# A change to a kernel

A Trainium2 kernel in raw Bass. Each change is traced through the code before it is run; then its result is given, and at the end why.

## The inputs

From the reference program:

~~~python
D_MODEL = 1024
BATCH = 1
SEQ = 512
DEPTH = 1
N_MEM = 256
ROPE_THETA = 500000.0
Q_BLOCK = 128
NEG_INF = -1e30
LN_EPS = 1e-5
RMS_EPS = 1e-6
DIFF_HEADS = 4
DIFF_QK_DIM = 64
DIFF_V_DIM = 128
DIFF_ROT_DIM = DIFF_QK_DIM // 4
MLA_HEADS = 4
MLA_Q_RANK = 256
MLA_KV_RANK = 128
MLA_NOPE_DIM = 128
MLA_ROPE_DIM = 64
MLA_V_DIM = 128
MIX_WIDTH = DIFF_HEADS * DIFF_V_DIM + MLA_HEADS * MLA_V_DIM
DIFF_Q_COLS = DIFF_HEADS * 2 * DIFF_QK_DIM
DIFF_K_COLS = DIFF_HEADS * 2 * DIFF_QK_DIM
DIFF_V_COLS = DIFF_HEADS * DIFF_V_DIM
IN_COLS = DIFF_Q_COLS + DIFF_K_COLS + DIFF_V_COLS + MLA_Q_RANK + MLA_KV_RANK + MLA_ROPE_DIM
IN_SPLITS = (DIFF_Q_COLS,
             DIFF_Q_COLS + DIFF_K_COLS,
             DIFF_Q_COLS + DIFF_K_COLS + DIFF_V_COLS,
             DIFF_Q_COLS + DIFF_K_COLS + DIFF_V_COLS + MLA_Q_RANK,
             DIFF_Q_COLS + DIFF_K_COLS + DIFF_V_COLS + MLA_Q_RANK + MLA_KV_RANK)
MEM_HEADS = 4
MEM_HEAD_DIM = 128
N_EXPERTS = 64
TOP_K = 8
~~~

The reference program's inputs, by name, type and shape:

~~~text
x: float32 [1, 512, 1024]
mem: float32 [1, 256, 1024]
positions: int32 [1, 512]
w_in: float32 [1, 1024, 1984]
lam_q1: float32 [1, 64]
lam_k1: float32 [1, 64]
lam_q2: float32 [1, 64]
lam_k2: float32 [1, 64]
diff_subln_g: float32 [1, 128]
mla_q_norm_g: float32 [1, 256]
mla_w_uq: float32 [1, 256, 768]
mla_kv_norm_g: float32 [1, 128]
mla_w_ukv: float32 [1, 128, 1024]
mla_out_norm_g: float32 [1, 128]
w_o: float32 [1, 1024, 1024]
ln1_g: float32 [1, 1024]
ln1_b: float32 [1, 1024]
mem_w_q: float32 [1, 1024, 512]
mem_w_k: float32 [1, 1024, 512]
mem_w_v: float32 [1, 1024, 512]
mem_w_o: float32 [1, 512, 1024]
ln2_g: float32 [1, 1024]
ln2_b: float32 [1, 1024]
router_w: float32 [1, 1024, 64]
router_bias: float32 [1, 64]
exp_w_gate: float32 [1, 64, 1024, 256]
exp_w_up: float32 [1, 64, 1024, 256]
exp_w_down: float32 [1, 64, 256, 1024]
sh_w_gate: float32 [1, 1024, 256]
sh_w_up: float32 [1, 1024, 256]
sh_w_down: float32 [1, 256, 1024]
ln3_g: float32 [1, 1024]
ln3_b: float32 [1, 1024]
~~~

## The kernel

This version passes the check below. Parts that the changes do not touch are left out, as marked.

~~~python
import math
from contextlib import ExitStack
import concourse.bass as bass
import numpy as np
from concourse import mybir
F32 = mybir.dt.float32
BF16 = mybir.dt.bfloat16
I32 = mybir.dt.int32
U32 = mybir.dt.uint32
ALU = mybir.AluOpType
ACT = mybir.ActivationFunctionType
AX = mybir.AxisListType
# ... lines 13 to 50 left out
LAST_TURNS = 3
EXTRA_TURNS = MAX_EXTRA // 3
# ... lines 53 to 64 left out
PLAIN = [whole(0), whole(1), halves(2, 3)]
SPLIT = [halves(0, 1), halves(2, 3)]
ROUNDS = 3
FIXED_TURNS = [SPLIT, SPLIT] + ROUNDS * [LONG, PLAIN, PLAIN] + [LONG]
FINAL_TURNS = [SPLIT]
LAST0 = len(FIXED_TURNS)
FIXED_ITEMS = [(k, parts) for k, items in enumerate(FIXED_TURNS) for parts in items]
LAST_ITEMS = [(0, parts) for parts in PLAIN]
FINAL_ITEMS = [(k, parts) for k, items in enumerate(FINAL_TURNS) for parts in items]
N_LAST = len(LAST_ITEMS)
N_FINAL = len(FINAL_ITEMS)
LAST_ITEM0 = len(FIXED_ITEMS)
EXTRA_COL = LAST_ITEM0 + LAST_TURNS * N_LAST
FINAL_COL = EXTRA_COL + MAX_EXTRA
LIST_COLS = FINAL_COL + N_FINAL
EXTRA_ROW = LAST0 - 1 + LAST_TURNS
FINAL_ROW = EXTRA_ROW + EXTRA_TURNS
FETCH_ROWS = FINAL_ROW + len(FINAL_TURNS)
# ... lines 83 to 98 left out
def build(nc, x, mem, positions, w_in, lam_q1, lam_k1, lam_q2, lam_k2, diff_subln_g, mla_q_norm_g,
# ... lines 100 to 103 left out
    y_rows = nc.dram_tensor("y_rows", (SEQ * TOP_K, D), F32, kind="Internal").ap()
    ctx = ExitStack()
    with ctx:
# ... lines 107 to 244 left out
        FIXED_FILLS = 4 * LAST0 // PLACES + 1
        assert 4 * LAST0 % PLACES == 0
# ... lines 247 to 255 left out
        def buffer(turn, w):
            return (4 * turn + w) % PLACES if isinstance(turn, int) and turn < LAST0 else w
        def fill(turn, w):
            return (4 * turn + w) // PLACES + 1 if isinstance(turn, int) and turn < LAST0 else turn - (LAST0 - FIXED_FILLS)
# ... lines 260 to 307 left out
        y_free = [sem(f"y_free{i}") for i in range(3)]
# ... lines 309 to 434 left out
        def last_start(k):
            return k * N_LAST + LAST_ITEM0
# ... lines 437 to 444 left out
        def last_uses(k, b):
            return k * (N_LAST // 3) + (LAST_ITEM0 + b) // 3
# ... lines 447 to 450 left out
                              ).then_inc(gate_in[b], 16)
                return
            eng.dma_start(SLOTS[b][0][:, 0, :, :], exp_w_gate[0, e, :, :].rearrange("e (p c) n -> (e p) c n", c=NC)
                          ).then_inc(gate_in[b], 16)
        def up_weights(eng, b, e):
            if b == BESIDE:
                for i, at in enumerate((slice(0, 6), slice(6, NC))):
                    eng.dma_start(BESIDE_UP[i], exp_w_up[0, e, :, :].rearrange("e (p c) n -> (e p) c n", c=NC)[:, at, :]
                                  ).then_inc(up_in[b], 16)
                return
            eng.dma_start(SLOTS[b][0][:, 1, :, :], exp_w_up[0, e, :, :].rearrange("e (p c) n -> (e p) c n", c=NC)
                          ).then_inc(up_in[b], 16)
        def gate_up_weights(eng, b, e):
            gate_weights(eng, b, e)
            up_weights(eng, b, e)
        def down_weights(eng, b, e):
            eng.dma_start(SLOTS[b][1][:, :, :], exp_w_down[0, e, :, :].rearrange("e (p c) n -> (e p) c n", c=2)
                          ).then_inc(down_in[b], 16)
        @block.sync
        def _(sp):
            sp.dma_start(X[:, 0, :], x[0, 0:P, :]).then_inc(x_in[0], 16)
            rows = w_in[0, :, :].rearrange("(p c) n -> p c n", c=NC)
            for c in range(NC):
                sp.dma_start(WIN[:, c, :], rows[:, c, :]).then_inc(win_in[c], 16)
            def quarters(dst, src, s):
                for q in range(4):
                    sp.dma_start(dst[32 * q:32 * q + 32, :].rearrange("i (g n) -> i g n", g=4),
                                 src[:, q * 256:(q + 1) * 256].rearrange("(g i) n -> i g n", g=4)).then_inc(s, 16)
            sp.dma_start(X[:, 1, :], x[0, P:2 * P, :]).then_inc(x_in[1], 16)
            for t in range(2, NT):
                quarters(X[:, t, :], x[0, t * P:(t + 1) * P, :], x_in[t])
            for m in range(2):
                quarters(MEMX[:, m, :], mem[0, m * P:(m + 1) * P, :], mem_in)
            for w, dst in ((mem_w_k, WK), (mem_w_v, WV)):
                sp.dma_start(dst, w[0, :, :].rearrange("(p c) n -> p c n", c=NC)).then_inc(wkv_in, 16)
            sp.dma_start(WUQ, mla_w_uq[0, :, :].rearrange("(c p) n -> p c n", c=2)).then_inc(lat_in, 16)
            sp.dma_start(WUKV, mla_w_ukv[0, :, :]).then_inc(lat_in, 16)
            for t in range(2, NT):
                sp.wait_ge(x_turned, t - 1)
                sp.dma_start(X[:, t, :], x[0, t * P:(t + 1) * P, :]).then_inc(x_again, 16)
            sp.wait_ge(grp_done, len(FRONT))
            copied(sp, AT_GROUP[("qp", NT - 1)])
            for i, g in enumerate((ln1_g, ln1_b)):
                sp.dma_start(LN1[:, i, :], g[0:1, :].partition_broadcast(P)).then_inc(ln1_in, 16)
            sp.dma_start(WQ, mem_w_q[0, :, :].rearrange("(p c) n -> p c n", c=NC)).then_inc(wq_in, 16)
            out_rows = w_o[0, :, :].rearrange("(c p) n -> p c n", c=NC)
            sp.wait_ge(aux_done, JOB[("kmem", 1)] + 1)
            sp.dma_start(WO[:, 0:4, :], out_rows[:, 0:4, :]).then_inc(wo_in[0], 16)
            sp.wait_ge(aux_done, JOB[("vmem", 1)] + 1)
            sp.dma_start(WO[:, 4:8, :], out_rows[:, 4:8, :]).then_inc(wo_in[1], 16)
            sp.dma_start(WO2, mem_w_o[0, :, :].rearrange("(c p) n -> p c n", c=4)).then_inc(wo2_in, 16)
            for i, g in enumerate((ln2_g, ln2_b)):
                sp.dma_start(LN2[:, i, :], g[0:1, :].partition_broadcast(P)).then_inc(ln2_in, 16)
            sp.dma_start(RW[:, :, :], router_w[0, :, :].rearrange("(p c) n -> p c n", c=NC)).then_inc(rw_in, 16)
            sp.wait_ge(o_done, UNIT[("m", NT - 1, HD - 1)] + 1)
            gate_up_weights(sp, 0, slice(0, 1))
            down_weights(sp, 0, slice(0, 1))
            gate_up_weights(sp, 1, slice(1, 2))
            down_weights(sp, 1, slice(1, 2))
            sp.wait_ge(aux_done, JOB[("out", NT - 1, 1)] + 1)
            for g, w in enumerate((sh_w_gate, sh_w_up)):
                sp.dma_start(SHARED[0][:, g, :, :], w[0, :, :].rearrange("(p c) n -> p c n", c=NC)
                             ).then_inc(sh_in, 16)
            sp.dma_start(SHARED[1], sh_w_down[0, :, :].rearrange("(p c) n -> p c n", c=2)).then_inc(sh_in, 16)
            sp.wait_ge(aux_done, JOB[("out2", NT - 1, 1)] + 1)
            gate_up_weights(sp, 2, slice(2, 3))
            down_weights(sp, 2, slice(2, 3))
            sp.wait_ge(ln2_done, 2 * (NT - 1))
            sp.wait_ge(ln2_last, 1)
            gate_up_weights(sp, 3, slice(3, 4))
            down_weights(sp, 3, slice(3, 4))
            def expert(k, b):
                return bass.ds(sp.value_load(fetch_i[0:1, bass.ds(k, 1), b:b + 1].rearrange("p k b -> p (k b)"),
                                             min_val=0, max_val=N_EXP - 1), 1)
            def gate_up_done(s):
                sp.wait_ge(gu_done, s + (NT + 1))
            def rows_done(s):
                sp.wait_ge(down_done, s + (NT + 1))
            sp.wait_ge(ahead_ready, 1)
            e_ahead, e_beside = (bass.ds(sp.value_load(ahead_i[0:1, i:i + 1], min_val=0, max_val=N_EXP - 1), 1)
                                 for i in range(2))
            sp.wait_ge(aux_done, JOB[("logits", 1)] + 1)
            gate_weights(sp, BESIDE, e_beside)
            def stretch(s, items, turn):
                turns = [turn_no for turn_no, _ in items]
                e = None
                freed = []
                for b, (turn_no, parts) in enumerate(items):
                    if b == 0 or turns[b - 1] != turn_no:
                        e = [expert(turn(turn_no), w) for w in range(4)]
                    more = b + 1 < len(items) and items[b + 1] == items[b]
                    ours = [] if more else [(w, e[w]) for w in sorted({w for _, w in parts})]
                    if ours:
                        sp.wait_ge(gate_done, s + (b + 1))
                    for w, no in ours:
                        gate_weights(sp, w, no)
                    if ours:
                        gate_up_done(s + b)
                    for w, no in ours:
                        up_weights(sp, w, no)
                    if freed:
                        rows_done(s + (b - 1))
                    for w, no in freed:
                        down_weights(sp, w, no)
                    freed = ours
                rows_done(s + (len(items) - 1))
                for w, no in freed:
                    down_weights(sp, w, no)
            def first_refill():
                sp.wait_ge(fetch_ready, 1)
                ours = [(w, expert(0, w + 2)) for w in range(2)] + [(w, expert(1, w - 2)) for w in (2, 3)]
                for b in range(2):
                    sp.wait_ge(gate_done, b + 1)
                    for w, no in ours[2 * b:2 * b + 2]:
                        gate_weights(sp, w, no)
                    sp.wait_ge(gu_done, NT + b)
                    for w, no in ours[2 * b:2 * b + 2]:
                        up_weights(sp, w, no)
                up_weights(sp, BESIDE, e_beside)
                sp.wait_ge(gu_done, NT + 2)
                gate_up_weights(sp, AHEAD, e_ahead)
                for b in range(2):
                    sp.wait_ge(down_done, NT + b)
                    for w, no in ours[2 * b:2 * b + 2]:
                        down_weights(sp, w, no)
                sp.wait_ge(down_done, NT + 2)
                down_weights(sp, AHEAD, e_ahead)
                down_weights(sp, BESIDE, e_beside)
            def ring_stretch():
                first_refill()
                freed = []
                for b, (turn_no, parts) in enumerate(FIXED_ITEMS):
                    if b < 2:
                        continue
                    more = FIXED_ITEMS[b + 1:b + 2] == [(turn_no, parts)]
                    comes = [] if more else [4 * turn_no + w + PLACES for w in sorted({w for _, w in parts})]
                    ours = [(j % PLACES, expert(j // 4 - 1, j % 4)) for j in comes if j < 4 * (LAST0 + 1)]
                    if ours:
                        sp.wait_ge(gate_done, b + 1)
                    for w, no in ours:
                        gate_weights(sp, w, no)
                    if ours:
                        gate_up_done(b)
                    for w, no in ours:
                        up_weights(sp, w, no)
                    if freed:
                        rows_done(b - 1)
                    for w, no in freed:
                        down_weights(sp, w, no)
                    freed = ours
                assert not freed
            ring_stretch()
            sp.wait_ge(counts_ready, 1)
            n_before = sp.value_load(counts_i[0:1, 1:2], min_val=LAST_TURNS - 1, max_val=LAST_TURNS + EXTRA_TURNS - 1)
            with sp.Fori(0, n_before) as k:
                stretch(last_start(k), LAST_ITEMS, lambda i: k + LAST0)
            stretch(last_start(n_before), LAST_ITEMS, lambda i: FINAL_ROW)
            first = last_start(n_before) + 1
            rows = y_rows.rearrange("(k t p) d -> t p k d", k=TOP_K, t=NT)
            def written(b):
                sp.wait_ge(y_free[last_ring(b + 1)], (last_uses(n_before, b + 1) + 1) * 16)
            def read_back(q, t):
                sp.dma_start(PAIRS[q][t], rows[t][:, 2 * q:2 * q + 2, :]).then_inc(pair_in[q][t], 16)
            for b in (-2, -1, 0):
                written(b)
            read_back(3, 0)
            read_back(3, 1)
            sp.wait_ge(xt_dve, first + 2)
            read_back(3, 2)
            gate_up_done(first + 2)
            read_back(3, 3)
            written(1)
            rows_done(first + 2)
            for t in range(NT):
                read_back(2, t)
            written(2)
            read_back(1, 0)
            read_back(1, 1)
            written(3)
            read_back(0, 0)
            read_back(0, 1)
            for t in (2, 3):
                sp.wait_ge(added, DVE_TERMS.index((t - 2, 6)) + 1)
                read_back(1, t)
                read_back(0, t)
            for t in range(NT):
                for i in range(2):
                    if t in POOL_TILES:
                        sp.wait_ge(ln3_pool, 2 * POOL_TILES.index(t) + i + 1)
                    else:
                        sp.wait_ge(ln3_done, i + 1)
                    sp.dma_start(out[0, t * P:(t + 1) * P, i * 512:(i + 1) * 512], X[:, t, i * 512:(i + 1) * 512]
                                 ).then_inc(out_stored, 16)
            sp.wait_ge(out_stored, 32 * NT)
        @block.gpsimd
        def _(pool):
            step = Chain(pool, pool_step)
            step(pool.memset(ident[:, :], 0.0))
            step(pool.affine_select(out=ident[:, :], in_=ident[:, :], compare_op=ALU.not_equal, fill=1.0,
                                    base=0, pattern=[[-1, P]], channel_multiplier=1))
            pool.memset(half[:, :], -0.5).then_inc(const_ready, 1)
            step(pool.memset(identb[:, :], 0.0))
            step(pool.affine_select(out=identb[:, :], in_=identb[:, :], compare_op=ALU.not_equal, fill=1.0,
                                    base=0, pattern=[[-1, P]], channel_multiplier=1))
            step(pool.memset(maskb[:, :], 0.0))
            step(pool.affine_select(out=maskb[:, :], in_=maskb[:, :], compare_op=ALU.is_ge, fill=-1e30,
                                    base=0, pattern=[[-1, P]], channel_multiplier=1))
            step(pool.memset(beforeb[:, :], 1.0))
            step(pool.affine_select(out=beforeb[:, :], in_=beforeb[:, :], compare_op=ALU.is_gt, fill=0.0,
                                    base=0, pattern=[[1, P]], channel_multiplier=-1))
            step(pool.memset(onesb[:, :], 1.0))
            step(pool.memset(tri8[:, :, :], 1.0))
            step(pool.affine_select(out=tri8[:, :, :], in_=tri8[:, :, :], compare_op=ALU.is_gt, fill=0.0,
                                    base=0, pattern=[[1, N_GRP], [-1, N_GRP]], channel_multiplier=0))
            for lo in (0, N_EXP):
                step(pool.iota(iota_i[:, 0:N_EXP], pattern=[[1, N_EXP]], base=lo, channel_multiplier=0))
                step(pool.tensor_copy(e_row[:, lo:lo + N_EXP], iota_i[:, 0:N_EXP]))
            step(pool.iota(iota_i[:, 0:N_EXP], pattern=[[0, N_EXP]], base=0, channel_multiplier=1))
            for half_row in range(2):
                step(pool.tensor_copy(e_colb[:, half_row * N_EXP:(half_row + 1) * N_EXP], iota_i[0:N_EXP, 0:N_EXP]))
            step(pool.tensor_copy(token_col[:, :], iota_i[:, 0:1]))
            for t in range(NT):
                step(pool.tensor_copy(token_parts[:, t, 0:1], iota_i[:, 0:1]))
                step(pool.memset(token_parts[:, t, 1:2], float(t * P - 2 * SEQ)))
            step(pool.iota(iota_i[:, 0:NT * TOP_K].rearrange("p (t k) -> p t k", t=NT), pattern=[[P, NT], [SEQ, TOP_K]],
                           base=-NO_ROW, channel_multiplier=0))
            step(pool.tensor_copy(choice_row[:, :], iota_i[:, 0:NT * TOP_K]))
            step(pool.memset(ranked[:, 0:1], 1.0))
            step(pool.memset(ranked[0:FIRST, 0:1], 0.0))
            step(pool.tensor_scalar(ranked[:, 1:2], ranked[:, 0:1], 1.0, None, ALU.subtract))
            for q in range(4):
                pool.memset(quarter[32 * q:32 * q + 32, :], float(q)).then_inc(pool_step, 1)
                step.n += 1
            pool.wait_ge(pool_step, step.n)
            pool.nop().then_inc(const_ready, 1)
            def powers(names):
                for name in names:
                    n, cols = power(name)
                    pool.wait_ge(pow_asked, n + 1)
                    pool.tensor_tensor(cols, cols, half[:, 0:cols.shape[1]], ALU.pow).then_inc(pow_done, 1)
# ... lines 691 to 710 left out
            step(pool.tensor_copy(base_tab[:, :], iota_i[:, 0:N_EXP]))
            pool.nop().then_inc(tables_ready, 1)
            def ln_power(name):
                powers([name])
                if name in SHIFTS:
                    n, cols = power(name)
                    i, nm = shift(name)
                    pool.wait_ge(pow_done, n + 1)
                    pool.tensor_tensor(nm, nm, cols, ALU.mult).then_inc(shift_ready, 1)
            parts_done = 0
            def affine(name, t, i, rows, done):
                v = X[:, t, (i % 2) * 512:(i % 2) * 512 + 512]
                r = rows[:, i // 2, (i % 2) * 512:(i % 2) * 512 + 512]
                if i >= 2:
                    pool.wait_ge(ln_part, parts_done)
                    pool.tensor_tensor(v, v, r, ALU.add).then_inc(done, 1)
                else:
                    pool.tensor_tensor(v, v, r, ALU.mult).then_inc(ln_part, 1)
            for _, what, arg in EVENTS:
                if what == "values" and arg[0] == "m" and arg[2] == HD - 1:
                    powers([("mix", arg[1])])
                elif what in ("ln1_stats", "ln2_stats"):
                    ln_power((what[:3], arg))
                elif what in ("ln1_affine", "ln2_affine"):
                    t, i = arg
                    if i == 0 and what == "ln1_affine":
                        pool.wait_ge(aux_done, JOB[("hT", t, 1)] + 1)
                        pool.wait_ge(ln1_in, 32)
                    elif i == 0:
                        pool.wait_ge(ln2_z, t + 1)
                        pool.wait_ge(ln2_in, 32)
                    parts_done += i < 2
                    if what == "ln1_affine":
                        affine("ln1", t, i, LN1, ln1_done)
                    else:
                        affine("ln2", t, i, LN2, ln2_done)
                        if i == 3:
                            store_h2(t)
            pool.wait_ge(aux_done, JOB[("out2", NT - 1, 1)] + 1)
            store_h2(NT - 1)
            pool.tensor_copy(QUARTER1, ident[:, :].rearrange("p (g i) -> p g i", g=4).unsqueeze(2).to_broadcast([P, 4, 4, 32])
                             ).then_inc(quarters_ready, 1)
            pool.wait_ge(rank_done, 1)
            step(pool.memset(PF[:, 0:2048], 0.0))
            for t in range(NT):
                pool.wait_ge(h2_stored[t], 16)
            pool.wait_ge(first_ready, 1)
            last_token = pool.to_reg(SEQ - 1)
            for i in range(2):
                pool.indirect_dma_start(
                    out=XG_FIRST[i], out_offset=None, in_=h2_rows,
                    in_offset=bass.IndirectOffsetOnAxis(ap=first_rows[:, i:i + 1], axis=0),
                    bounds_check=last_token, oob_is_err=False).then_inc(first_in[i], 16)
            pool.wait_ge(lists_ready, 1)
            def gather(col, p):
                if isinstance(col, int):
                    at = [lists[:, g, col:col + 1] for g in range(4)]
                else:
                    pool.tensor_copy(idx_col[:, p, :], lists[:, :, bass.ds(col, 1)].rearrange("p g o -> p (g o)")
                                     ).then_inc(idx_ready, 1)
                    pool.wait_ge(idx_ready, 1)
                    pool.sem_clear(idx_ready)
                    at = [idx_col[:, p, g:g + 1] for g in range(4)]
                for g in range(4):
                    pool.indirect_dma_start(
                        out=XG[p][:, g * 256:(g + 1) * 256], out_offset=None,
                        in_=h2_rows.rearrange("t (q d) -> (t q) d", q=4),
                        in_offset=bass.IndirectOffsetOnAxis(ap=at[g], axis=0),
                        bounds_check=last_quarter, oob_is_err=False).then_inc(xg_in[p], 16)
            def scatter(s, col, p):
                copied = s + 1 if isinstance(s, int) and s < 2 else s + 2
                pool.wait_ge(y_act, copied)
                pool.wait_ge(y_dve, copied)
                if isinstance(col, int):
                    at = choices[:, col:col + 1]
                else:
                    pool.tensor_copy(to_col[:, p:p + 1], choices[:, bass.ds(col, 1)]).then_inc(to_ready, 1)
                    pool.wait_ge(to_ready, 1)
                    pool.sem_clear(to_ready)
                    at = to_col[:, p:p + 1]
                pool.indirect_dma_start(
                    out=y_rows, out_offset=bass.IndirectOffsetOnAxis(ap=at, axis=0),
                    in_=Y[p], in_offset=None,
                    bounds_check=last_row, oob_is_err=False).then_inc(y_free[p], 16)
            last_quarter = pool.to_reg(4 * SEQ - 1)
            last_row = pool.to_reg(SEQ * TOP_K - 1)
            gather(2, 2)
            pool.wait_ge(gu_done, NT + 2)
            gather(3, 0)
            scatter(0, 0, 0)
            gather(4, 1)
            scatter(1, 1, 1)
            def turned(i):
                pool.wait_ge(xt_dve, i)
            def stretch(s, n, at, first=0):
                for b in range(first, n):
                    turned(s + b)
                    if isinstance(s, int) and s + b == 2:
                        pool.wait_ge(gate_done, 3)
                    gather(s + (b + 3), at(b))
                    if b > first:
                        scatter(s + (b - 1), s + (b - 1), at(b - 1))
                scatter(s + (n - 1), s + (n - 1), at(n - 1))
            stretch(0, LAST_ITEM0, ring, first=2)
            pool.wait_ge(counts_ready, 1)
            n_before = pool.value_load(counts_i[0:1, 1:2], min_val=LAST_TURNS - 1, max_val=LAST_TURNS + EXTRA_TURNS - 1)
            with pool.Fori(0, n_before) as k:
                stretch(last_start(k), N_LAST, last_ring)
            s = last_start(n_before)
            final_col = pool.value_load(counts_i[0:1, 2:3], min_val=0, max_val=FINAL_COL)
            for b in range(N_LAST):
                turned(s + b)
                if b < N_FINAL:
                    gather(final_col + b, last_ring(b))
                if b:
                    scatter(s + (b - 1), s + (b - 1), last_ring(b - 1))
            scatter(s + (N_LAST - 1), s + (N_LAST - 1), last_ring(N_LAST - 1))
            for b in range(N_FINAL):
                scatter(s + (N_LAST + b), final_col + b, last_ring(b))
            def last_pass(t, i):
                h = slice(i * 512, (i + 1) * 512)
                pool.wait_ge(scaled, 2 * POOL_TILES.index(t) + i + 1)
                pool.tensor_tensor(X[:, t, h], ZC[t][:, h], LN3[:, 1, h], ALU.add).then_inc(ln3_pool, 1)
            for t in POOL_TILES:
                powers([("ln3", t)])
                for i in range(2):
                    last_pass(t, i)
            powers([("ln3", NT - 1)])
            pool.wait_ge(ln3_pool, 2 * len(POOL_TILES))
        @block.scalar
        def _(act):
            act.wait_ge(const_ready, 1)
            act.activation(spare[:, :], half[:, :], ACT.Copy)
            def small_loads():
                act.wait_ge(win_in[NC - 1], 16)
                with nc.allow_non_contiguous_dma(reason="a few hundred words"):
                    act.dma_start(pos_i[:, :], positions[0, :].rearrange("(t p) -> p t", p=P)).then_inc(small_in, 16)
                    for i, v in enumerate((lam_q1, lam_k1, lam_q2, lam_k2)):
                        act.dma_start(lam_in[:, i, :], v[0:1, :].partition_broadcast(P)).then_inc(small_in, 16)
                    act.dma_start(gcol[:, 0:2], mla_q_norm_g[0, :].rearrange("(c p) -> p c", p=P)).then_inc(small_in, 16)
                    for i, v in enumerate((mla_kv_norm_g, diff_subln_g, mla_out_norm_g)):
                        act.dma_start(gcol[:, 2 + i:3 + i], v[0, :].rearrange("(p c) -> p c", c=1)).then_inc(small_in, 16)
                for i, v in enumerate((ln1_g, ln1_b)):
                    act.dma_start(ln1_col[:, i, :], v[0, :].rearrange("(p c) -> p c", c=NC)).then_inc(ln1_col_in, 16)
                act.dma_start(rbias[:, :], router_bias[0:1, :].partition_broadcast(P)).then_inc(small_in, 16)
            def copy(dst, src, s, scale=1.0):
                act.activation(dst, src, ACT.Copy, scale=scale).then_inc(s, 1)
            def drain_group(j):
                act.wait_ge(grp_done, j + 1)
                front_dest(act, j, lambda dst, src, g: copy(dst, src, grp_act, 1.0 if g is None else g))
            def lam():
                act.wait_ge(lam_dots, 1)
                act.activation(lam_sc[:, 2:4], lam_sc[:, 0:2], ACT.Exp).then_inc(lam_exps, 1)
            for j in range(len(FRONT)):
                if not on_dve(j):
                    drain_group(j)
                if FRONT[j] == ("xT", 1, 0):
                    small_loads()
                if FRONT[j] == ("proj", 2, 1):
                    act.wait_ge(range_ready, 1)
                    act.activation(sinT[:, :, :], sinT[:, :, :], ACT.Sin).then_inc(trig_ready, 1)
                    act.activation(cosT[:, :, :], cosT[:, :, :], ACT.Sin).then_inc(trig_ready, 1)
                    lam()
            def exps(u):
                kind = UNITS[u][0]
                n = keys(u)
                scale = {"d": SCALE_D, "m": SCALE_M, "x": SCALE_X}[kind]
# ... lines 878 to 964 left out
            def y_copy(s, b, p, uses):
                act.wait_ge(down_done, s + (b + NT + 1))
                if not isinstance(uses, int) or uses:
                    act.wait_ge(y_free[p], uses * 16)
# ... lines 969 to 1000 left out
            def stretch(s, k, n, at, uses, first=0):
                for b in range(first, n):
                    if b > first:
                        ht_copy(s + (b + NT - 1), b - 1, lag(b - 1))
                    silu(s + (b + NT), b, lag(b))
                    if b == n - 1:
                        ht_copy(s + (b + NT), b, lag(b))
                    if b > first:
                        y_copy(s, b - 1, at(b - 1), uses(k, b - 1))
                y_copy(s, n - 1, at(n - 1), uses(k, n - 1))
            stretch(0, 0, LAST_ITEM0, ring, ring_uses, first=2)
            final_rows()
            n_short = act.value_load(counts_i[0:1, 0:1], min_val=LAST_TURNS, max_val=LAST_TURNS + EXTRA_TURNS)
            with act.Fori(0, n_short) as k:
                stretch(last_start(k), k, N_LAST, last_ring, last_uses)
            s = last_start(n_short)
# ... lines 1017 to 1033 left out
        def _(dve):
# ... lines 1035 to 1133 left out
            def turn(dst, src, s):
                dve.transpose(dst.rearrange("p c (g i) -> p g c i", g=4),
                              src.rearrange("p (g j c) -> p g c j", g=4, c=NC)).then_inc(s, 1)
            for j in range(len(FRONT)):
# ... lines 1138 to 1141 left out
                if FRONT[j] == ("proj", 3, 0):
                    for t in range(2, NT):
                        dve.wait_ge(x_in[t], 64)
                        turn(AT[:, :, t * P:(t + 1) * P], X[:, t, :], x_turned)
                if FRONT[j] == ("proj", 3, 2):
                    dve.wait_ge(mem_in, 128)
                    for m in range(2):
                        turn(MEMT[:, :, m * P:(m + 1) * P], MEMX[:, m, :], mem_turned)
# ... lines 1150 to 1418 left out
            last = fetch_i[:, LAST0 - 1:EXTRA_ROW, :]
            extra = fetch_i[:, EXTRA_ROW:FINAL_ROW, :]
            final = fetch_i[:, FINAL_ROW:FETCH_ROWS, :]
# ... lines 1422 to 1460 left out
            def y_copy(s, b, p, uses):
                dve.wait_ge(down_done, s + (b + NT + 1))
                if not isinstance(uses, int) or uses:
                    dve.wait_ge(y_free[p], uses * 16)
# ... lines 1465 to 1504 left out
            def stretch(s, k, n, at, uses, first=0):
                for b in range(first, n):
                    xg_transpose(s + (b + 1), at(b + 1), rows_loaded(k, b + 1, at, uses))
                    hidden(s + (b + NT), b, lag(b))
                    if b > first:
                        y_copy(s, b - 1, at(b - 1), uses(k, b - 1))
                    if isinstance(s, int) and 2 <= b <= NT + 1:
                        gate_of_choices(b - 2)
                    if isinstance(s, int) and 2 <= b - NT <= OWNERS + 1:
                        extra_owners(b - NT - 2)
                    if isinstance(s, int) and b == NT + OWNERS + 1:
                        item_counts()
                y_copy(s, n - 1, at(n - 1), uses(k, n - 1))
            stretch(0, 0, LAST_ITEM0, ring, ring_uses, first=2)
            n_short = dve.value_load(counts_i[0:1, 0:1], min_val=LAST_TURNS, max_val=LAST_TURNS + EXTRA_TURNS)
            with dve.Fori(0, n_short) as k:
                stretch(last_start(k), k, N_LAST, last_ring, last_uses)
            dve.wait_ge(y_act, 1)
            dve.wait_ge(y_dve, 1)
            s = last_start(n_short)
# ... lines 1525 to 1557 left out
        def _(pe):
# ... lines 1559 to 1895 left out
            def stretch(s, items, turn, at, overlap=True, first=0):
                n = len(items)
                parts = [[(r, buffer(turn(k), w)) for r, w in p] for k, p in items]
                def slots(b):
                    return sorted({w for _, w in items[b][1]})
                def rows_free(b):
                    for w in slots(b):
                        k = turn(items[b][0])
                        pe.wait_ge(down_in[buffer(k, w)], fill(k, w) * 16)
                    free = 1 if isinstance(s, int) and b < 2 else s + (b + 2 - lag(b))
                    pe.wait_ge(y_act, free)
                    pe.wait_ge(y_dve, free)
                    pe.wait_ge(ht_copied, s + (b + NT + 1))
                for b in range(first, n):
                    pe.wait_ge(xt_dve, s + b)
                    pe.wait_ge(h_ready, s + (b + NT + 1 - lag(b)))
                    for g, (arrived, done) in enumerate(((gate_in, gate_done), (up_in, gu_done))):
                        for w in slots(b):
                            k = turn(items[b][0])
                            loads = 2 if g == 1 and buffer(k, w) == BESIDE else 1
                            pe.wait_ge(arrived[buffer(k, w)], fill(k, w) * loads * 16)
                        for c in range(NC):
                            for r, w in parts[b]:
                                last = nc.tensor.matmul(banks[b % 2][r, g * F_EXP:(g + 1) * F_EXP], XGT[at(b)][:, c, r],
                                                        gate_up_chunk(w, g, c), start=(c == 0), stop=(c == NC - 1))
                        last.then_inc(done, 1)
                        if b > first and g == 0 and overlap:
                            h_transpose(s + (b + NT - 1), b - 1)
                    if not overlap:
                        h_transpose(s + (b + NT), b)
                        rows_free(b)
                        rows_half(0, b, parts[b])
                        rows_half(1, b, parts[b]).then_inc(down_done, 1)
                    elif b > first:
                        rows_free(b - 1)
                        for i in range(2):
                            last = rows_half(i, b - 1, parts[b - 1])
                            if b == n - 1 and i == 0:
                                h_transpose(s + (b + NT), b)
                        last.then_inc(down_done, 1)
                if not overlap:
                    return
                rows_free(n - 1)
                rows_half(0, n - 1, parts[n - 1])
                rows_half(1, n - 1, parts[n - 1]).then_inc(down_done, 1)
            stretch(0, FIXED_ITEMS, lambda i: i, ring, first=2)
            pe.wait_ge(counts_ready, 1)
            n_short = pe.value_load(counts_i[0:1, 0:1], min_val=LAST_TURNS, max_val=LAST_TURNS + EXTRA_TURNS)
            with pe.Fori(0, n_short) as k:
                stretch(last_start(k), LAST_ITEMS, lambda i: k + LAST0, last_ring)
            stretch(last_start(n_short), FINAL_ITEMS, lambda i: n_short + (LAST0 + i), last_ring, overlap=False)
            pe.wait_ge(diag_ready, len(PE_TERMS))
            pe.wait_ge(y_act, last_start(n_short) + (N_FINAL + 1))
            pe.wait_ge(y_dve, last_start(n_short) + (N_FINAL + 1))
# ... lines 1950 to 1994 left out
~~~

## The check

Each version is built for the chip and then run in the instruction-level simulator with its race detector on. The run must end, and the outputs must be finite and agree with the reference within bounds. A version can fail by a data race, a semaphore race, a deadlock, NaN or inf, wrong values, a read of memory that it has not written, or a refusal by the build. The simulator fills memory that was never written with NaN and refuses most reads of bytes that still belong to an earlier tile.

## Change 1, to the kernel above

~~~diff
--- before.py
+++ after.py
@@ -791,7 +791,7 @@
                 pool.indirect_dma_start(
                     out=y_rows, out_offset=bass.IndirectOffsetOnAxis(ap=at, axis=0),
                     in_=Y[p], in_offset=None,
-                    bounds_check=last_row, oob_is_err=False).then_inc(y_free[p], 16)
+                    bounds_check=last_row, oob_is_err=False, compute_op=ALU.add).then_inc(y_free[p], 16)
             last_quarter = pool.to_reg(4 * SEQ - 1)
             last_row = pool.to_reg(SEQ * TOP_K - 1)
             gather(2, 2)
~~~

### Trace

1. The diff has one hunk. In `scatter`, on the gpsimd queue, `compute_op=ALU.add` is added to the indirect DMA from `Y[p]` into `y_rows`. The index column, the bounds, `y_free[p]` and its increment of 16 stay. What changes is the access to the DRAM tensor `y_rows`: it was written, and now it is read, added to and written.

2. Is the operation legal on this queue? The call is `pool.indirect_dma_start(... out=y_rows ... in_=Y[p] ...)`. The Trainium skill, in "DMA: Bandwidth & Descriptors", ties per-element accumulation to descriptors generated in software on GpSimd, and it speaks of an indirect scatter with accumulate-add as a form that runs. `y_rows` lies in DRAM, and `Y[p]` is already the source of this DMA in the passing version, so PSUM, which a DMA cannot reach, is not involved. The destination is F32; the dtype of `Y` is in a left-out line. Nothing printed gives the build a ground for refusal.

3. Who writes `y_rows` before the first scatter? The tensor is `nc.dram_tensor("y_rows", (SEQ * TOP_K, D), F32, kind="Internal")`, 4096 rows of 1024 floats, 16 MiB. It is not an input, so no data arrives in it from outside. The printed uses are `out=y_rows` in `scatter`, and `rows = y_rows.rearrange(...)` on the sync queue, which `read_back` only reads. No printed line zeroes it.

4. Could the zero fill `step(pool.memset(PF[:, 0:2048], 0.0))` serve? It writes an on-chip region `PF`, and no printed DMA moves that region to `y_rows`. The printed gpsimd code from there to the first scatter has the `h2_stored` waits, two gathers into `XG_FIRST`, the gathers into `XG`, and then `scatter(0, 0, 0)`. Lines 691 to 710 and other ranges are left out; whether one of them stores to `y_rows` is not visible. The printed read-back gives no sign of a fill: it waits only on `y_free` and other progress semaphores, none of them for an initial store of this tensor.

5. First trip. `scatter(0, 0, 0)` waits for `y_act >= 1` and `y_dve >= 1`, takes `choices[:, 0:1]`, and issues the DMA. For each in-bounds index r the engine now fetches `y_rows[r, :]`, adds `Y[0]` and stores the sum. The fetched bytes have had no writer, so they hold the simulator's NaN fill. NaN plus a finite value is NaN, so row r becomes NaN.

6. Middle and last trips. `scatter(1, 1, 1)` and `scatter(s + (b - 1), ...)` do the same on other rows, down to the final ones with `final_col + b`. `choices` maps an item's lanes to (choice, token) rows: `choice_row` is built with steps `[P, NT]` and `[SEQ, TOP_K]`, so each pair has its own row among 4096. A row with one contribution is never first given a finite value by an earlier scatter. An accidental second visit would not help either, since NaN stays NaN under addition.

7. Do consecutive accumulates race? Scatter 1 carries no wait on `y_free[0]`, so two read-modify-writes may be in flight together. The skill warns that an accumulate beside another access of the same bytes can lose a write. With the distinct rows of step 6 the bytes differ; lanes without a row carry an index offset by `NO_ROW`, whose value is left out, and `bounds_check=last_row` with `oob_is_err=False` drops them if they exceed 4095. How widely the race detector marks an indirect destination is not shown, so a reported race remains possible but not established.

8. Is the NaN consumed? Sync waits in `written(b)` on `y_free`, and then `read_back(q, t)` loads all pairs q = 0 to 3 and all four tiles into `PAIRS`. Each token's eight rows enter the final sum, which leads to the third normalisation and to `out`. A multiplication by a gate weight would not clear NaN. So every token's output becomes NaN, unless the first undefined read is itself refused.

9. Semaphores and progress: each scatter still adds 16 to `y_free[p]`, so the waits `uses * 16` and `(last_uses(...) + 1) * 16` are met as before. No hang arises.

10. Ranking: the accumulate onto DRAM with no visible initial write comes first and touches every scattered row on every schedule. Its natural symptom is NaN carried through `PAIRS` to `out`; a refusal of the unwritten read is the near alternative, and a reported race between accumulates is weaker. The forecast is a failure by NaN.

Verdict before the run: it produces NaN or inf (chance of passing: 4 in 100).

### Result

The version produced NaN or inf.

~~~text
NonfiniteError: y_rows has 262144 nan elements, 100%
~~~

## Trying a fix

Steps 3, 5 and 8 found this fault. The message's 262144 elements fit one `read_back` of `y_rows`, 128 x 2 x 1024; its 100% says that every row fetched by one such load accumulated onto unwritten NaN. A zero fill must precede all scatters.

~~~diff
--- before.py
+++ after.py
@@ -503,4 +503,8 @@
                 sp.dma_start(LN2[:, i, :], g[0:1, :].partition_broadcast(P)).then_inc(ln2_in, 16)
             sp.dma_start(RW[:, :, :], router_w[0, :, :].rearrange("(p c) n -> p c n", c=NC)).then_inc(rw_in, 16)
+            sp.wait_ge(const_ready, 2)
+            for j in range(8):
+                sp.dma_start(y_rows[j * 512:(j + 1) * 512, :].rearrange("(p r) (b n) -> p (r b) n", p=64, n=64),
+                             ident[0:64, 64:128].unsqueeze(1).to_broadcast([64, 128, 64])).then_inc(out_stored, 16)
             sp.wait_ge(o_done, UNIT[("m", NT - 1, HD - 1)] + 1)
             gate_up_weights(sp, 0, slice(0, 1))
@@ -642,5 +646,5 @@
                     sp.dma_start(out[0, t * P:(t + 1) * P, i * 512:(i + 1) * 512], X[:, t, i * 512:(i + 1) * 512]
                                  ).then_inc(out_stored, 16)
-            sp.wait_ge(out_stored, 32 * NT)
+            sp.wait_ge(out_stored, 32 * NT + 128)
         @block.gpsimd
         def _(pool):
@@ -798,4 +802,5 @@
             pool.wait_ge(gu_done, NT + 2)
             gather(3, 0)
+            pool.wait_ge(out_stored, 128)
             scatter(0, 0, 0)
             gather(4, 1)
~~~

Eight DMAs copy the zero block `ident[0:64, 64:128]` over all 4096 rows, and `out_stored` reaches 128 before the first scatter. Its later increments come from stores ordered after that wait, and the last wait grows by 128, so no new semaphore is needed. Remaining risks: `ident` is only likely F32, `out_stored` may have a user in a left-out line, and accumulates in flight may be reported as a race. Chance of passing: 77 in 100.

The patched version passed the check.

The pass confirms that the zero fill supplies the missing first addend with every scatter still accumulating, and that sharing `out_stored` brings no reported race. The patched version was not run on a chip. The fault is cured and the change kept in full; the cost is the fill's DMAs on the sync queue and a first scatter that waits for them. That `ident` is F32 and that no left-out line uses `out_stored` were guesses, marked as such or as risks.

## Why change 1 failed

An accumulating DMA reads its destination before it writes it; the Trainium skill says so in "DMA: Bandwidth & Descriptors". With the check's NaN fill, the first such read of an `Internal` tensor needs an earlier writer. Before the change the plain overwrite was the protection: each row's value came from `Y[p]` alone. A chip would be harmed too: it would add whatever DRAM held before (not run).

The trace in hindsight. Steps 3 and 5 decided it: no printed writer of `y_rows` precedes the first accumulate. Step 10 is false in "Its natural symptom is NaN carried through `PAIRS` to `out`": the message names `y_rows`, so the check stopped before `out`. Step 8's forecast that every output becomes NaN is likewise not shown by the run.

Step 4 rested on left-out lines for the absence of a zero fill, and said so; the 100% settles that no fill reached the rows that were read. Step 7's possible race between accumulates is answered by the patched version: it issues the same accumulates, and the check reported none.

To carry over. When a plain DMA store becomes an accumulating one, find the line that gives the destination the starting values that the sum needs, here zero, and the wait that orders it before the first accumulate; an internal DRAM tensor that only the store itself wrote has none.
